# A change to a kernel

A Trainium2 kernel in Tile for eight cores. Each change is traced through the code before it is run; then its result is given, and at the end why.

## The reference

~~~python
import jax, jax.numpy as jnp
from jax import lax
import numpy as np
D_MODEL = 1024
BATCH = 1
SEQ = 512
DEPTH = 1
HEAD_DIM = 64
N_HEADS_SB = 8
N_HEADS_FOX = 8
D_SB = N_HEADS_SB * HEAD_DIM
D_FOX = N_HEADS_FOX * HEAD_DIM
D_MIX = D_SB + D_FOX
D_IN = 3 * D_SB + 3 * D_FOX + N_HEADS_FOX
D_FF = 2816
D_PLE = 256
BLOCK_Q = 128
EPS = 1e-6
FFN_RES_WEIGHT = 0.5
FORGET_BIAS_INIT = 3.0
kernel_name = "hybrid_stickbreak_fox_macaron_block"
def rms_norm(x, g):
    xf = x.astype(jnp.float32)
    y = xf * lax.rsqrt(jnp.mean(xf * xf, axis=-1, keepdims=True) + EPS)
    return (y * g.astype(jnp.float32)).astype(x.dtype)
def swiglu(h, w_gate, w_up, w_down):
    return (jax.nn.silu(h @ w_gate) * (h @ w_up)) @ w_down
def split_heads(t, n_heads):
    b, s, _ = t.shape
    return t.reshape(b, s, n_heads, HEAD_DIM).transpose(0, 2, 1, 3)
def merge_heads(t):
    b, h, s, d = t.shape
    return t.transpose(0, 2, 1, 3).reshape(b, s, h * d)
def stick_breaking_block(q_blk, k_pre, v_pre, q_start):
    n_q = q_blk.shape[2]
    n_k = k_pre.shape[2]
    z = jnp.einsum('bhqd,bhkd->bhqk', q_blk.astype(jnp.float32), k_pre.astype(jnp.float32)) * (HEAD_DIM ** -0.5)
    t_idx = q_start + jnp.arange(n_q)[:, None]
    s_idx = jnp.arange(n_k)[None, :]
    causal = s_idx < t_idx
    log_1m_beta = jnp.where(causal, jax.nn.log_sigmoid(-z), 0.0)
    tail = lax.cumsum(log_1m_beta, axis=3, reverse=True) - log_1m_beta
    a = jnp.where(causal, jnp.exp(jax.nn.log_sigmoid(z) + tail), 0.0)
    return jnp.einsum('bhqk,bhkd->bhqd', a, v_pre.astype(jnp.float32))
def forgetting_block(q_blk, k_pre, v_pre, fcum_q, fcum_k, q_start):
    n_q = q_blk.shape[2]
    n_k = k_pre.shape[2]
    logits = jnp.einsum('bhqd,bhkd->bhqk', q_blk.astype(jnp.float32), k_pre.astype(jnp.float32)) * (HEAD_DIM ** -0.5)
    logits = logits + fcum_q[..., :, None] - fcum_k[..., None, :]
    t_idx = q_start + jnp.arange(n_q)[:, None]
    s_idx = jnp.arange(n_k)[None, :]
    logits = jnp.where(s_idx <= t_idx, logits, -jnp.inf)
    w = jax.nn.softmax(logits, axis=-1)
    return jnp.einsum('bhqk,bhkd->bhqd', w, v_pre.astype(jnp.float32))
def token_mixer(h, w_in, b_forget, sb_group_g, fox_group_g, w_out):
    b, s, _ = h.shape
    proj = h @ w_in
    o = np.cumsum([0, D_SB, D_SB, D_SB, D_FOX, D_FOX, D_FOX, N_HEADS_FOX])
    q_sb = split_heads(proj[..., o[0]:o[1]], N_HEADS_SB)
    k_sb = split_heads(proj[..., o[1]:o[2]], N_HEADS_SB)
    v_sb = split_heads(proj[..., o[2]:o[3]], N_HEADS_SB)
    q_fx = split_heads(proj[..., o[3]:o[4]], N_HEADS_FOX)
    k_fx = split_heads(proj[..., o[4]:o[5]], N_HEADS_FOX)
    v_fx = split_heads(proj[..., o[5]:o[6]], N_HEADS_FOX)
    f_logit = proj[..., o[6]:o[7]].astype(jnp.float32) + b_forget.astype(jnp.float32)
    fcum = lax.cumsum(jax.nn.log_sigmoid(f_logit), axis=1).transpose(0, 2, 1)
    outs_sb, outs_fx = [], []
    for i in range(s // BLOCK_Q):
        s0 = i * BLOCK_Q
        s1 = s0 + BLOCK_Q
        outs_sb.append(stick_breaking_block(q_sb[:, :, s0:s1], k_sb[:, :, :s1], v_sb[:, :, :s1], s0))
        outs_fx.append(forgetting_block(q_fx[:, :, s0:s1], k_fx[:, :, :s1], v_fx[:, :, :s1],
                                        fcum[:, :, s0:s1], fcum[:, :, :s1], s0))
    o_sb = merge_heads(jnp.concatenate(outs_sb, axis=2))
    o_fx = merge_heads(jnp.concatenate(outs_fx, axis=2))
    merged = jnp.concatenate([rms_norm(o_sb, sb_group_g), rms_norm(o_fx, fox_group_g)], axis=-1)
    return merged.astype(h.dtype) @ w_out
def setup_float32(seed: int = 0) -> dict:
    key = jax.random.key(0)
    ks = iter(jax.random.split(key, 32))
    def dense(shape, fan_in):
        return jax.random.normal(next(ks), (DEPTH,) + shape, jnp.float32) * (fan_in ** -0.5)
    def gain(dim):
        return 1.0 + 0.02 * jax.random.normal(next(ks), (DEPTH, dim), jnp.float32)
    inp = {}
    inp["x"] = jax.random.normal(next(ks), (BATCH, SEQ, D_MODEL), jnp.float32)
    inp["p"] = jax.random.normal(next(ks), (DEPTH, BATCH, SEQ, D_PLE), jnp.float32)
    inp["ffn1_pre_g"] = gain(D_MODEL)
    inp["ffn1_w_gate"] = dense((D_MODEL, D_FF), D_MODEL)
    inp["ffn1_w_up"] = dense((D_MODEL, D_FF), D_MODEL)
    inp["ffn1_w_down"] = dense((D_FF, D_MODEL), D_FF)
    inp["ffn1_post_g"] = gain(D_MODEL)
    inp["mix_pre_g"] = gain(D_MODEL)
    inp["w_in"] = dense((D_MODEL, D_IN), D_MODEL)
    inp["b_forget"] = FORGET_BIAS_INIT + 0.5 * jax.random.normal(next(ks), (DEPTH, N_HEADS_FOX), jnp.float32)
    inp["sb_group_g"] = gain(D_SB)
    inp["fox_group_g"] = gain(D_FOX)
    inp["w_out"] = dense((D_MIX, D_MODEL), D_MIX)
    inp["mix_post_g"] = gain(D_MODEL)
    inp["ffn2_pre_g"] = gain(D_MODEL)
    inp["ffn2_w_gate"] = dense((D_MODEL, D_FF), D_MODEL)
    inp["ffn2_w_up"] = dense((D_MODEL, D_FF), D_MODEL)
    inp["ffn2_w_down"] = dense((D_FF, D_MODEL), D_FF)
    inp["ffn2_post_g"] = gain(D_MODEL)
    inp["ple_pre_g"] = gain(D_MODEL)
    inp["w_ple_gate"] = dense((D_MODEL, D_MODEL), D_MODEL)
    inp["w_ple_proj"] = dense((D_PLE, D_MODEL), D_PLE)
    inp["ple_post_g"] = gain(D_MODEL)
    return inp
def reference_float32(x, p, ffn1_pre_g, ffn1_w_gate, ffn1_w_up, ffn1_w_down, ffn1_post_g,
              mix_pre_g, w_in, b_forget, sb_group_g, fox_group_g, w_out, mix_post_g,
              ffn2_pre_g, ffn2_w_gate, ffn2_w_up, ffn2_w_down, ffn2_post_g,
              ple_pre_g, w_ple_gate, w_ple_proj, ple_post_g):
    for i in range(DEPTH):
        f1 = swiglu(rms_norm(x, ffn1_pre_g[i]), ffn1_w_gate[i], ffn1_w_up[i], ffn1_w_down[i])
        x = x + FFN_RES_WEIGHT * rms_norm(f1, ffn1_post_g[i])
        m = token_mixer(rms_norm(x, mix_pre_g[i]), w_in[i], b_forget[i],
                        sb_group_g[i], fox_group_g[i], w_out[i])
        x = x + rms_norm(m, mix_post_g[i])
        f2 = swiglu(rms_norm(x, ffn2_pre_g[i]), ffn2_w_gate[i], ffn2_w_up[i], ffn2_w_down[i])
        x = x + FFN_RES_WEIGHT * rms_norm(f2, ffn2_post_g[i])
        gate = jax.nn.sigmoid(rms_norm(x, ple_pre_g[i]) @ w_ple_gate[i])
        e = gate * (p[i] @ w_ple_proj[i])
        x = x + rms_norm(e, ple_post_g[i])
    return x
_drawn_inputs = setup_float32
def setup_float32(seed=0):
    import zlib
    import numpy as np
    out = dict(_drawn_inputs(seed))
    spreads = {}
    factors = {'ffn1_pre_g': 3.938,
     'ffn1_post_g': 5.565,
     'mix_pre_g': 3.333,
     'sb_group_g': 23.919,
     'fox_group_g': 24.442,
     'mix_post_g': 12.32,
     'ffn2_pre_g': 24.019,
     'ffn2_post_g': 37.685,
     'ple_pre_g': 33.9,
     'ple_post_g': 24.111}
    for name, (base, spread) in spreads.items():
        noise = np.random.default_rng([zlib.crc32(name.encode()), seed]).standard_normal(out[name].shape)
        drawn = base * np.exp(spread * noise) if base else spread * noise
        out[name] = __import__('jax').numpy.asarray(drawn.astype(out[name].dtype))
    for name, factor in factors.items():
        out[name] = (out[name] * factor).astype(out[name].dtype)
    return out
def setup_inputs():
    return {k: jnp.asarray(v).astype(jnp.bfloat16) for k, v in setup_float32(0).items()}
def reference(**inputs):
    out = reference_float32(**{k: v.astype(jnp.float32) for k, v in inputs.items()})
    return jax.tree.map(lambda v: v.astype(jnp.bfloat16), out)
~~~

## The kernel

This version passes the check below. Parts that the changes do not touch are left out, as marked.

~~~python
import concourse.bass as bass
from concourse import mybir
from concourse.libnrt import PhysicalAddress, get_dma_mask_from_physical, logical_to_physical_core_id
AF = mybir.ActivationFunctionType
ALU = mybir.AluOpType
BF = mybir.dt.bfloat16
F16 = mybir.dt.float16
F32 = mybir.dt.float32
EPS = 1e-6
ACT_SCALE = 2.0 ** -6
NEG = -1.0e30
AGC = ((0, 1), (1, 4), (4, 8))
RSC = ((0, 2), (2, 5), (5, 7), (7, 8))
LN_SET = "natural_log_exp_and_others"
def input_shard_spec():
    a = ("core_a", "core_b", "hbm")
    spec = {
        "p": (None, None, a, None),
        "b_forget": (None, a),
    }
    for n in ("ffn1", "ffn2"):
        spec[n + "_w_gate"] = (None, None, a)
        spec[n + "_w_up"] = (None, None, a)
        spec[n + "_w_down"] = (None, a, None)
    return spec
class Kernel:
    def __init__(self, tc, ins, outs, pool, pp):
        self.tc, self.nc, self.ins, self.out = tc, tc.nc, ins, outs[0]
        self.pool, self.pp = pool, pp
        self.n = 0
    def sb(self, shape, dt, name, tag=None):
        return self.pool.tile(shape, dt, name=name, tag=tag or name)
    def after(self, later, earlier):
        self.tc.add_manual_dep(
            later.ins,
            earlier.ins.name,
            mybir.DependencyInfo(mybir.DependencyClass.Sync, mybir.DependencyReason.DATA),
            reason="load order",
        )
    def mm(self, out, lhsT, rhs, start, stop, share=False):
        return self.nc.tensor.matmul(out, lhsT, rhs, start=start, stop=stop, skip_group_check=share)
    def buffers(self):
        sb = self.sb
        self.B = [self.pp.tile([128, 512], F32, name=f"bank{i}") for i in range(8)]
        self.rs = {}
        self.ag = {}
        for n in (1, 2):
            self.rs[n] = [sb([128, 8, b - a, 64], F16, f"rsin{n}_{a}") for a, b in RSC]
            self.ag[n] = [sb([128, b - a, 8, 64], F16, f"agin{n}_{a}") for a, b in AGC]
        self.oin = sb([128, 8, 64], F16, "oin")
        self.fin = sb([128, 8, 512], BF, "fin")
    def shared(self):
        t = self.rs[1] + self.ag[1] + [self.oin] + self.ag[2] + self.rs[2] + [self.fin]
        return [x[:] for x in t]
    def consts(self):
        nc, sb = self.nc, self.sb
        g = nc.gpsimd
        self.identb = sb([128, 128], BF, "identb")
        self.ident = sb([128, 128], F16, "ident")
        self.onesb = sb([128, 128], BF, "onesb")
        self.blkb = sb([128, 128], BF, "blkb")
        self.eps = sb([128, 1], F32, "eps")
        self.epss = sb([128, 1], F32, "epss")
        self.un = sb([128, 128], F16, "un")
        self.negones = sb([128, 128], F16, "negones")
        self.masksb = sb([128, 128], BF, "masksb")
        self.maskfx = sb([128, 128], BF, "maskfx")
        self.tri = sb([128, 512], BF, "tri")
        self.pair = sb([128, 128], F32, "pair")
        self.one32 = sb([1, 1], F32, "one32")
        nc.vector.memset(self.one32[:], 1.0)
        v = nc.vector
        v.memset(self.eps[:], EPS)
        v.memset(self.epss[:], EPS * ACT_SCALE * ACT_SCALE)
        self.wrm = sb([128, 512], BF, "wrm")
        self.twosb = sb([128, 128], BF, "twosb")
        v.memset(self.onesb[:], 1.0)
        v.memset(self.wrm[:], 0.0)
        v.memset(self.ident[:], 1.0)
        v.memset(self.twosb[:], 2.0)
        def sel(t, base, mult, step, op, fill, n=128):
            g.affine_select(out=t, in_=t, pattern=[[step, n]], compare_op=op, fill=fill, base=base, channel_multiplier=mult)
        sel(self.ident[:], 0, 1, -1, ALU.is_equal, 0.0)
        v.tensor_copy(self.identb[:], self.ident[:])
    def consts_late(self):
        nc = self.nc
        g, v = nc.gpsimd, nc.vector
        def sel(t, base, mult, step, op, fill, n=128):
            g.affine_select(out=t, in_=t, pattern=[[step, n]], compare_op=op, fill=fill, base=base, channel_multiplier=mult)
        g.memset(self.un[:], -1.0)
        sel(self.un[:], 0, 1, -1, ALU.is_ge, 0.0)
# ... lines 92 to 95 left out
        sel(self.maskfx[:], 0, 1, -1, ALU.is_ge, NEG)
        g.memset(self.tri[:], 1.0)
        sel(self.tri[:], 0, -1, 1, ALU.is_ge, 0.0, 512)
        g.memset(self.blkb[:], 0.0)
        g.memset(self.blkb[0:64, 0:64], 1.0)
        g.memset(self.blkb[64:128, 64:128], 1.0)
        g.memset(self.fin[:], 0.0)
        g.memset(self.pair[:], 0.0)
        for b in (-64, 0, 64):
            sel(self.pair[:], b, 1, -1, ALU.not_equal, 1.0 / 1024)
    def load_first(self):
        nc, sb, ins = self.nc, self.sb, self.ins
        x = ins["x"]
        self.x = [sb([128, 1024], BF, f"x{i}", f"early{i}") for i in range(4)]
        self.gpre = sb([8, 128], BF, "gpre")
        self.wg, self.wu, self.wd = {}, {}, {}
        def ldx(i, h=None, eng=None):
            c = slice(0, 1024) if h is None else slice(h * 512, h * 512 + 512)
            (eng or nc.sync).dma_start(out=self.x[i][:, c], in_=x[0, i * 128:(i + 1) * 128, c])
        ldx(0, 0)
# ... lines 116 to 124 left out
    def alloc_ffn(self, n):
        self.wg[n] = [self.sb([128, 2, 352], BF, f"wg{n}_{j}", f"wg{j}") for j in range(4)]
        self.wu[n] = [self.sb([128, 2, 352], BF, f"wu{n}_{j}", f"wu{j}") for j in range(4)]
        self.wd[n] = self.sb([128, 3, 1024], BF, f"wd{n}", "wd")
    def load_gu(self, n, j):
        nc = self.nc
        r = slice(j * 256, (j + 1) * 256)
        a = nc.sync.dma_start(out=self.wg[n][j][:], in_=self.ins[f"ffn{n}_w_gate"][0, r, :].rearrange("(k p) f -> p k f", p=128))
        nc.sync.dma_start(out=self.wu[n][j][:], in_=self.ins[f"ffn{n}_w_up"][0, r, :].rearrange("(k p) f -> p k f", p=128))
        return a
    def load_down(self, n):
        nc = self.nc
        w = self.ins[f"ffn{n}_w_down"]
        a = nc.sync.dma_start(out=self.wd[n][:, 0:2, :], in_=w[0, 0:256, :].rearrange("(k p) f -> p k f", p=128))
        nc.sync.dma_start(out=self.wd[n][0:96, 2, :], in_=w[0, 256:352, :])
        return a
    def load_small(self):
        nc, sb, ins = self.nc, self.sb, self.ins
# ... lines 143 to 151 left out
        self.pid = nc.sync.partition_id()
        nc.sync.dma_start(out=self.xo[:], in_=ins["x"][0, bass.ds(self.pid * 64, 64), :])
    def load_win(self):
        nc, sb, ins = self.nc, self.sb, self.ins
        self.wq = sb([128, 8, 384], BF, "wq")
        self.wf = sb([128, 8, 1], BF, "wf")
        w = ins["w_in"]
        for s, b in enumerate((0, 3, 1, 4, 2, 5)):
            nc.sync.dma_start(
                out=self.wq[:, :, s * 64:(s + 1) * 64],
                in_=w[0, :, bass.ds(self.pid * 64 + b * 512, 64)].rearrange("(k p) f -> p k f", p=128),
            )
        nc.sync.dma_start(out=self.wf[:], in_=w[0, :, bass.ds(self.pid + 3072, 1)].rearrange("(k p) f -> p k f", p=128))
    def load_wout(self, gate):
        nc = self.nc
        self.wo = self.sb([128, 8, 1024], BF, "wo")
        w = self.ins["w_out"]
        for h in range(2):
            for s in range(0, 8, 4):
                r = slice(h * 512 + s * 64, h * 512 + (s + 4) * 64)
                d = nc.sync.dma_start(
                    out=self.wo[h * 64:(h + 1) * 64, s:s + 4, :], in_=w[0, r, :].rearrange("(s p) n -> p s n", p=64)
                )
                if h == 0 and s == 0:
                    self.after(d, gate)
    def load_ple(self, gate):
        nc, sb, ins = self.nc, self.sb, self.ins
# ... lines 179 to 189 left out
    def load_pleg(self):
        nc, sb, ins = self.nc, self.sb, self.ins
        self.wpg = [sb([128, 1024], BF, f"wpg{k}", f"early{k}") for k in range(8)]
        for k in range(8):
            nc.sync.dma_start(out=self.wpg[k][:], in_=ins["w_ple_gate"][0, k * 128:(k + 1) * 128, :])
    def rstd(self, out, ss, scale, eps):
        nc = self.nc
        self.n += 1
        t = self.sb([128, ss.shape[1]], F32, f"ln{self.n}")
        nc.scalar.activation(t[:], ss, AF.Ln, bias=eps[:, 0:1], scale=scale)
        return nc.scalar.activation(out, t[:], AF.Exp, scale=-0.5)
    def warm(self, n, bank, cols=512):
        for _ in range(n):
            self.mm(self.B[bank][:, 0:cols], self.onesb[:], self.wrm[:, 0:cols], True, True)
    def prenorm_x(self):
        nc, B = self.nc, self.B
        self.hT = [self.sb([128, 8, 256], F16, f"hT{h}") for h in range(2)]
        self.gp = self.sb([128, 8], F32, "gp")
        self.xst = {}
        self.dg = [self.sb([128, 128], F16, f"dgx{i}") for i in range(4)]
# ... lines 210 to 232 left out
    def trans_x(self, half, kp, bank):
        st = self.B[bank]
        for i in range(2):
            for kk in range(2):
                k, c = kp * 2 + kk, kk * 256 + i * 128
                t = half * 2 + i
                self.mm(st[:, c:c + 128], self.x[t][:, k * 128:(k + 1) * 128], self.dg[t][:], True, True)
    def evac_x(self, half, kp, bank, eng):
        nc, st = self.nc, self.B[bank]
# ... lines 242 to 252 left out
    MS = ((0, 128), (128, 128), (256, 96))
    def gu(self, n, half, ks, rhs, ms=(0, 1, 2)):
        c = slice(half * 256, half * 256 + 256) if half is not None else slice(0, 512)
        for k in ks:
            for m in ms:
                o, w = self.MS[m]
                for t, bank in ((self.wg, m), (self.wu, 3 + m)):
                    self.mm(
                        self.B[bank][:w, c], t[n][k // 2][:, k % 2, o:o + w], rhs(k),
                        (k == 0) and half in (None, 0), k == 7, share=True,
                    )
    def silu(self, n, m):
        nc, B = self.nc, self.B
        o, w = self.MS[m]
        s = self.sb([128, 512], F16, f"silu{n}_{m}", f"silu{m}")
        nc.scalar.activation(s[:w, :], B[m][:w, :], AF.Silu)
        nc.vector.scalar_tensor_tensor(
            out=self.act[n][m][:w, :], in0=B[3 + m][:w, :], scalar=ACT_SCALE, in1=s[:w, :], op0=ALU.mult, op1=ALU.mult
        )
    DB = (6, 7, 0, 3, 1, 4, 2, 5)
    def down(self, n, cc, sem0):
        nc, B = self.nc, self.B
        def step(d, m):
            o, w = self.MS[m]
            self.mm(B[self.DB[d]][:], self.wd[n][:w, m, d * 128:(d + 1) * 128], self.act[n][m][:w, :], m == 0, m == 2)
        for d in range(6):
            for m in range(2):
                step(d, m)
        sd, c = None, 0
        for d in range(8):
            for m in range(2 if d < 6 else 0, 3):
                step(d, m)
            a, b = RSC[c]
            if d == a:
                sd = self.sb([128, 8, b - a, 64], F16, f"rsout{n}_{c}", f"rsout{c}")
            src = B[self.DB[d]][:].rearrange("p (s t) -> p s t", s=8)
            if d % 2 == 1:
                nc.scalar.copy(sd[:, :, d - a, :], src)
            else:
                nc.vector.tensor_copy(sd[:, :, d - a, :], src)
            if d == b - 1:
                k = cc.remote_dma_broadcast_einops(
                    self.rs[n][c][:], sd[:], remote_sem=cc.sems[sem0 + c], rearrange="R p S d t -> S p R d t"
                )
                cc.wait_inc(cc.sems[sem0 + c], k, acquire=[self.rs[n][c][:]])
                c += 1
    def chain_begin(self, tag, sf, st, gpost, gpp, gsq, xy):
        sb = self.sb
        return dict(
            tag=tag, sf=sf, st=st, gpost=gpost, gpp=gpp, gsq=gsq, xy=xy, first=True,
            u=sb([128, 8, 64], F16, f"u{tag}"),
            ug=sb([128, 8, 64], F16, f"ug{tag}"),
            sq=sb([128, 8, 64], BF, f"sq{tag}"),
            xu=sb([128, 8, 64], BF, f"xu{tag}"),
        )
    def chain_chunk(self, ch, f, k0, k1):
        nc = self.nc
        k = slice(k0, k1)
        n = k1 - k0
        f = f.rearrange("p (k t) -> p k t", k=n)
        def g(t):
            return t[:, k].unsqueeze(2).to_broadcast([128, n, 64])
        nc.scalar.activation(ch["sq"][:, k, :], f, AF.Square)
        nc.vector.tensor_mul(ch["xu"][:, k, :], f, ch["xy"][:, k, :])
        nc.vector.tensor_mul(ch["ug"][:, k, :], f, g(ch["gpp"]))
        for kk in range(k0, k1):
            nc.scalar.activation(ch["u"][:, kk, :], f[:, kk - k0, :], AF.Copy, scale=ch["gpost"][:, kk:kk + 1])
    def sums_f(self, ch, k0, k1):
        for kk in range(k0, k1):
            self.mm(ch["sf"][:, 0:64], self.onesb[:], ch["sq"][:, kk, :], kk == 0, kk == 7)
    def sums_s(self, ch, k0, k1):
        st = ch["st"]
        for kk in range(k0, k1):
            self.mm(st[:, 64:128], ch["gsq"][:, kk:kk + 1].to_broadcast([128, 128]), ch["sq"][:, kk, :], kk == 0, kk == 7, share=True)
        for kk in range(k0, k1):
            self.mm(st[:, 128:192], self.twosb[:], ch["xu"][:, kk, :], False, kk == 7, share=True)
    def chain_end(self, ch, eps, xg, s0, send):
        nc, sb, tag, st = self.nc, self.sb, ch["tag"], ch["st"]
        v = nc.vector
        r = sb([128, 64], F16, f"r{tag}")
        self.rstd(r[:], ch["sf"][:, 0:64], 1.0 / 1024, eps)
        q = [sb([128, 64], F32, f"q{tag}{i}") for i in range(4)]
        w = sb([128, 8, 64], F16, f"w{tag}")
        def wr(a, b):
            v.tensor_mul(w[:, a:b, :], ch["ug"][:, a:b, :], r[:].unsqueeze(1).to_broadcast([128, b - a, 64]))
        v.tensor_mul(q[0][:], st[:, 64:128], r[:])
        wr(0, 1)
        v.tensor_add(q[1][:], q[0][:], st[:, 128:192])
        wr(1, 2)
        v.tensor_mul(q[2][:], q[1][:], r[:])
        wr(2, 4)
        v.tensor_add(q[3][:], q[2][:], s0[:])
        r1 = sb([128, 64], F16, f"rn{tag}")
        self.rstd(r1[:], q[3][:], 1.0 / 1024, self.eps)
        wr(4, 8)
        v.tensor_add(w[:, 0:4, :], w[:, 0:4, :], xg[:, 0:4, :])
        v.tensor_add(w[:, 4:8, :], w[:, 4:8, :], xg[:, 4:8, :])
        h = sb([128, 8, 64], F16, f"h{tag}")
        for i, (a, b) in enumerate(AGC):
            v.tensor_mul(h[:, a:b, :], w[:, a:b, :], r1[:].unsqueeze(1).to_broadcast([128, b - a, 64]))
            send(i, h[:, a:b, :])
        return r, q[3]
    def chain_x(self, ch, r, x):
        nc, sb, tag = self.nc, self.sb, ch["tag"]
        v = nc.vector
        t = sb([128, 8, 64], F16, f"t{tag}")
        xn = sb([128, 8, 64], F32, f"x{tag}")
        v.tensor_mul(t[:], ch["u"][:], r[:].unsqueeze(1).to_broadcast([128, 8, 64]))
        v.tensor_add(xn[:], t[:], x[:])
        return xn
    def times(self, name, x, g, scale=1.0):
        t = self.sb([128, 8, 64], F16, name)
        self.nc.vector.scalar_tensor_tensor(
            out=t[:], in0=x[:], scalar=scale, in1=g.unsqueeze(2).to_broadcast([128, 8, 64]), op0=ALU.mult, op1=ALU.mult
        )
        return t
    def gate_mm(self, out, src, ks):
        for k in ks:
            for h in range(2):
                self.mm(
                    out[h * 64:(h + 1) * 64, :], src[:, k, :], self.wpg[k][:, h * 512:(h + 1) * 512], k == 0, k == 7, share=True
                )
    def back(self, src, dst):
        for k in range(8):
            h = k // 4
            self.mm(dst[h * 64:(h + 1) * 64, (k % 4) * 128:(k % 4 + 1) * 128], src[:, k, :], self.ident[:], True, True)
    def reduce_rs(self, n, c, bank):
        a, b = RSC[c]
        w = (b - a) * 64
        for R in range(8):
            self.mm(self.B[bank][:, 0:w], self.ident[:], self.rs[n][c][:, R, :, :], R == 0, R == 7)
        return self.B[bank][:, 0:w]
    def gather(self, cc, n, i, src, sem):
        k = cc.remote_dma_broadcast_einops(self.ag[n][i][:], src, remote_sem=cc.sems[sem], repeat="R p k t -> S p k R t")
        cc.wait_inc(cc.sems[sem], k, acquire=[self.ag[n][i][:]])
    def hk(self, n, k):
        for i, (a, b) in enumerate(AGC):
            if a <= k < b:
                return self.ag[n][i][:, k - a, :, :].rearrange("p r t -> p (r t)")
    def qkv(self):
        nc, B, sb = self.nc, self.B, self.sb
        def qk(k):
            h = self.hk(1, k)
            self.mm(B[0][:], self.wq[:, k, 0:128], h, k == 0, k == 7)
            self.mm(B[1][:], self.wq[:, k, 128:256], h, k == 0, k == 7)
        def vf(k):
            h = self.hk(1, k)
            for i in range(4):
                bank, o = B[2 + i // 2], (i % 2) * 129
                first = k == 0 and i % 2 == 0
                self.mm(bank[:, o:o + 128], h[:, i * 128:(i + 1) * 128], self.wq[:, k, 256:384], first, k == 7, share=True)
                self.mm(bank[:, o + 128:o + 129], h[:, i * 128:(i + 1) * 128], self.wf[:, k, :], False, k == 7, share=True)
        for k in range(4):
            qk(k)
            vf(k)
        for k in range(4, 8):
            qk(k)
        for k in range(4, 8):
            vf(k)
        self.q = sb([128, 512], F16, "q")
        self.k = sb([128, 512], F16, "k")
        self.v = sb([128, 4, 128], F16, "v")
        nc.scalar.mul(self.q[:], B[0][:], 0.125)
        nc.vector.tensor_copy(self.k[:], B[1][:])
        spf = sb([128, 4], F32, "spf")
        for i in range(2):
            fv = B[2 + i][:, 0:258].rearrange("p (i c) -> p i c", i=2)
            nc.scalar.activation(spf[:, 2 * i:2 * i + 2], fv[:, :, 128], AF.Softplus, bias=self.negb[:], scale=-1.0)
        fhi = sb([128, 4], BF, "fhi")
        flo = sb([128, 4], BF, "flo")
        nc.vector.tensor_copy(fhi[:], spf[:])
        nc.vector.tensor_sub(flo[:], spf[:], fhi[:])
        self.fhl = (fhi, flo)
        for i in range(2):
            fv = B[2 + i][:, 0:258].rearrange("p (i c) -> p i c", i=2)
            nc.vector.tensor_copy(self.v[:, 2 * i:2 * i + 2, :], fv[:, :, 0:128])
    def attention(self):
        nc, B, sb = self.nc, self.B, self.sb
# ... lines 431 to 439 left out
        L = [B[2][:, 256:384], B[2][:, 0:256], B[1][:, 0:384], B[0][:, 0:512]]
# ... lines 441 to 444 left out
        def logits(i):
            self.mm(L[i], q[64:128, i * 128:(i + 1) * 128], k[64:128, 0:(i + 1) * 128], i != 0, False, share=True)
            self.mm(L[i][:, i * 128:(i + 1) * 128], self.identb[:], self.maskfx[:], False, True, share=True)
        def un(j):
            for jj in range(3, j, -1):
                self.mm(z[j][:, (jj - j) * 128:], self.negones[:], sp[jj][:], False, False, share=True)
            self.mm(z[j], self.un[:], sp[j][:], False, True, share=True)
# ... lines 452 to 454 left out
        for i in (2, 1, 0):
            logits(i)
        nl, nm, P, ssum = [None] * 4, [None] * 4, [None] * 4, [None] * 4
        for i in (3, 2, 1, 0):
            w = (i + 1) * 128
            nl[i] = sb([128, w], F32, f"nl{i}")
            nm[i] = sb([128, 1], F32, f"nm{i}")
            nc.vector.tensor_tensor_reduce(
                out=nl[i][:], in0=L[i], in1=cb[:, 0:w], scale=-1.0, scalar=3.0e38, op0=ALU.add, op1=ALU.min, accum_out=nm[i][:]
            )
        for j in (1, 0):
            un(j)
        dg = {}
        a = [sb([128, 512 - j * 128], F16, f"a{j}") for j in range(4)]
        def aexp(j):
            nc.scalar.activation(a[j][:], z[j], AF.Exp)
        aexp(3)
        aexp(2)
        for i in (3, 2, 1, 0):
            w = (i + 1) * 128
            P[i] = sb([128, w], F16, f"P{i}")
            ssum[i] = sb([128, 1], F32, f"ssum{i}")
            nc.scalar.activation(P[i][:], nl[i][:], AF.Exp, bias=nm[i][:], scale=-1.0, accum_out=ssum[i][:])
        aexp(1)
        aexp(0)
        osb, ofx = B[3][0:64, :], B[7][64:128, :]
        so = sb([128, 8, 64], F16, "so")
        PT = sb([128, 4, 512], F16, "PT")
        def norm(i):
            rc = sb([128, 1], F32, f"rc{i}")
            dg[i] = sb([128, 128], F16, f"dg{i}")
            nc.vector.reciprocal(rc[:], ssum[i][:])
            nc.vector.tensor_scalar_mul(dg[i][:], self.ident[:], rc[:])
            for j in range(i + 1):
                self.mm(L[i][:, j * 128:(j + 1) * 128], P[i][:, j * 128:(j + 1) * 128], dg[i][:], True, True)
        def back(i, eng):
            src = L[i].rearrange("p (j c) -> p j c", c=128)
            dst = PT[:, 0:i + 1, i * 128:(i + 1) * 128]
            if eng is nc.scalar:
                nc.scalar.copy(dst, src)
            else:
                nc.vector.tensor_copy(dst, src)
        def pv(i):
            for j in range(i + 1):
                self.mm(ofx[:, i * 128:(i + 1) * 128], v[:, j, 64:128], PT[:, j, i * 128:(i + 1) * 128], j == 0, j == i)
        norm(3)
        norm(2)
        back(3, nc.vector)
        norm(1)
        back(2, nc.vector)
        norm(0)
        pv(3)
        back(1, nc.scalar)
        back(0, nc.vector)
        pv(2)
        for j in range(4):
            self.mm(osb[:, j * 128:512], v[:, j, 0:64], a[j][:], j == 0, j == 3)
        nc.scalar.copy(so[0:64].rearrange("p s t -> p (s t)"), osb)
        pv(1)
        pv(0)
        nc.vector.tensor_copy(so[64:128].rearrange("p s t -> p (s t)"), ofx)
        return so
    def group_norm(self):
        nc, B, sb = self.nc, self.B, self.sb
        ss = B[7][:, 0:64]
        sq = sb([128, 8, 64], BF, "sqo")
        w = sb([128, 8, 64], F16, "wo_")
        nc.scalar.activation(sq[:, 0:4, :], self.oin[:, 0:4, :], AF.Square)
        nc.vector.tensor_mul(sq[:, 4:8, :], self.oin[:, 4:8, :], self.oin[:, 4:8, :])
        for kk in range(8):
            self.mm(ss, self.blkb[:], sq[:, kk, :], kk == 0, kk == 7)
        nc.vector.tensor_mul(w[:], self.oin[:], self.gg.unsqueeze(2).to_broadcast([128, 8, 64]))
        r = sb([128, 64], F16, "ro")
        self.rstd(r[:], ss, 1.0 / 512, self.eps)
        mg = sb([128, 8, 64], F16, "mg")
        for h in range(2):
            k = slice(h * 4, h * 4 + 4)
            nc.vector.tensor_mul(mg[:, k, :], w[:, k, :], r[:].unsqueeze(1).to_broadcast([128, 4, 64]))
        self.mg = mg
    def mix_out(self, c, bank):
        m = self.B[bank][:, 0:128]
        for dd in range(2):
            d = c * 2 + dd
            for s in range(8):
                self.mm(
                    m[:, dd * 64:dd * 64 + 64], self.wo[:, s, d * 128:(d + 1) * 128], self.mg[:, s, :],
                    s == 0 and dd == 0, s == 7, share=True,
                )
        return m
    def run(self, cc):
        nc, B, sb = self.nc, self.B, self.sb
        A, V = nc.scalar, nc.vector
# ... lines 547 to 572 left out
        def hA(k):
            return self.hT[0][:, k, :]
        def hB(k):
            return self.hT[1][:, k, :]
# ... lines 577 to 592 left out
        g1post, gmpre, gmpost, g2pre, g2post, gppre = (gt[:, i * 8:(i + 1) * 8] for i in range(6))
        for t in (g1post, g2post):
            V.tensor_scalar_mul(t, t, 0.5)
        gpp = [sb([128, 8], F32, f"gpp{i}") for i in range(3)]
        for t, a, b, f in zip(gpp, (g1post, gmpost, g2post), (gmpre, g2pre, gppre), (1.0, 1.0, 0.5)):
            V.scalar_tensor_tensor(out=t[:], in0=a, scalar=f, in1=b, op0=ALU.mult, op1=ALU.mult)
        gph = sb([128, 8], F32, "gph")
# ... lines 600 to 611 left out
        xg = sb([128, 8, 64], F16, "xg0")
        V.tensor_mul(xg[:], xT[:], gmpre.unsqueeze(2).to_broadcast([128, 8, 64]))
        xy = sb([128, 8, 64], F16, "xy0")
        V.tensor_mul(xy[:], xT[:], g1post.unsqueeze(2).to_broadcast([128, 8, 64]))
        self.gu(1, 1, (3,), hB)
        self.gu(1, 1, (4, 5, 6, 7), hB, (0,))
# ... lines 618 to 626 left out
        nc.scalar.preload_act_table_set(LN_SET)
        self.down(1, cc, 0)
        redb = (6, 0, 1, 7)
        ch = self.chain_begin("f1", B[2], B[3], g1post, gpp[0], gs[:, 0:8], xy)
        for c in range(4):
            f = self.reduce_rs(1, c, redb[c])
            self.chain_chunk(ch, f, *RSC[c])
            if c == 1:
                self.sums_f(ch, *RSC[0])
                self.sums_s(ch, *RSC[0])
        self.sums_f(ch, 2, 8)
        self.sums_s(ch, 2, 8)
        self.warm(14, 4)
        r, s0 = self.chain_end(ch, self.epss, xg, s0, lambda i, h: self.gather(cc, 1, i, h, 4 + i))
        gate = nc.scalar.preload_act_table(AF.Softplus)
        x1 = self.chain_x(ch, r, xT)
        x16 = sb([128, 8, 64], F16, "x16")
        nc.scalar.copy(x16[:], x1[:])
        xg = self.times("xg1", x1, g2pre)
        xy = self.times("xy1", x1, gmpost)
        xgp = self.times("xgp", x1, gppre, 0.5)
        self.qkv()
        self.alloc_ffn(2)
        self.load_wout(gate)
        self.load_ple(gate)
        for j in range(4):
            self.load_gu(2, j)
        self.load_down(2)
        so = self.attention()
        k = cc.remote_dma_broadcast_einops(self.oin[:], so[:], remote_sem=cc.sems[7], rearrange="R p S t -> S p R t")
        cc.wait_inc(cc.sems[7], k, acquire=[self.oin[:]])
        pT = sb([128, 2, 64], BF, "pT")
        for j in range(2):
            self.mm(B[1][:, j * 64:(j + 1) * 64], self.prow[:, j * 128:(j + 1) * 128], self.identb[0:64, 0:64], True, True)
        V.tensor_copy(pT[:], B[1][:, 0:128].rearrange("p (j t) -> p j t", j=2))
        self.gate_mm(B[6], xgp, range(8))
        pas = sb([128, 512], F32, "pas", "junk1")
        x2T = sb([128, 512], F32, "x2T", "junk0")
        ppg = sb([128, 512], F32, "ppg")
        self.group_norm()
        A.copy(pas[:], B[6][:])
        for j in range(2):
            for h in range(2):
                self.mm(B[0][h * 64:(h + 1) * 64, :], pT[:, j, :], self.wpp[:, j, h * 512:(h + 1) * 512], j == 0, j == 1, share=True)
        self.back(x16, B[1])
        V.tensor_scalar_mul(ppg[:], B[0][:], 0.5)
        A.copy(x2T[:], B[1][:])
        ch = self.chain_begin("m2", B[0], B[1], gmpost, gpp[1], gs[:, 16:24], xy)
        mb = (4, 5, 2, 3)
        for c in range(4):
            m = self.mix_out(c, mb[c])
            self.chain_chunk(ch, m, c * 2, c * 2 + 2)
        ugp = sb([128, 8, 64], F16, "ugp")
        for k in range(8):
            A.activation(ugp[:, k, :], ch["u"][:, k, :], AF.Copy, scale=gph[:, k:k + 1])
        self.sums_f(ch, 0, 8)
        self.sums_s(ch, 0, 8)
        self.gate_mm(B[6], ugp, range(8))
        self.back(ch["u"], B[7])
        self.warm(2, 2)
        r, s2 = self.chain_end(ch, self.eps, xg, s0, lambda i, h: self.gather(cc, 2, i, h, 8 + i))
        for h in range(2):
            self.mm(B[2][h * 64:(h + 1) * 64, 0:1], r[0:1, :], self.ident[0:1, 0:1], h == 0, True, share=True)
            self.mm(B[2][h * 64:(h + 1) * 64, 1:2], s2[0:1, :], self.one32[0:1, 0:1], False, True, share=True)
        rs2 = sb([128, 2], F32, "rs2T")
        A.copy(rs2[:], B[2][:, 0:2])
        nc.scalar.preload_act_table(AF.Silu)
        x2 = self.chain_x(ch, r, x1)
        xy = self.times("xy2", x2, g2post)
        V.scalar_tensor_tensor(out=pas[:], in0=B[6][:], scalar=rs2[:, 0:1], in1=pas[:], op0=ALU.mult, op1=ALU.add)
        V.scalar_tensor_tensor(out=x2T[:], in0=B[7][:], scalar=rs2[:, 0:1], in1=x2T[:], op0=ALU.mult, op1=ALU.add)
        s2T = sb([128, 1], F32, "s2T")
        V.tensor_scalar(out=s2T[:], in0=rs2[:, 1:2], scalar1=1.0 / 1024, scalar2=EPS, op0=ALU.mult, op1=ALU.add)
        def h2(k):
            return self.hk(2, k)
        self.gu(2, None, (0, 1, 2, 3), h2)
        for m in range(3):
            self.gu(2, None, (4, 5, 6, 7), h2, (m,))
            self.silu(2, m)
        nc.scalar.preload_act_table_set("exp_and_others")
        self.down(2, cc, 11)
        pb, ut, st, s1p = B[3], B[5], B[1], B[7]
        st2 = sb([128, 8, 2], BF, "st2")
        V.memset(st2[:], 1.0 / 1024)
        V.tensor_scalar_mul(st2[:, :, 1], gs[:, 32:40], 1.0 / 1024)
        two = sb([128, 1], BF, "two")
        V.memset(two[:], 2.0 / 1024)
        mhalf = sb([128, 1], F32, "mhalf")
        V.memset(mhalf[:], -0.5)
        def rpow(out, ms):
            nc.gpsimd.tensor_tensor(out=out, in0=ms, in1=mhalf[:], op=ALU.pow)
        ch = self.chain_begin("f3", None, None, g2post, gpp[2], None, xy)
        redb = (6, 0, 4, 2)
        def sums(a, b):
            for k in range(a, b):
                for h in range(2):
                    o = st[h * 64:(h + 1) * 64]
                    self.mm(o[:, 0:2], ch["sq"][:, k, :], st2[:, k, :], k == 0, k == 7, share=True)
            for k in range(a, b):
                for h in range(2):
                    o = s1p[h * 64:(h + 1) * 64]
                    self.mm(o[:, 0:1], ch["xu"][:, k, :], two[:], k == 0, k == 7, share=True)
        for c in range(4):
            f = self.reduce_rs(2, c, redb[c])
            self.chain_chunk(ch, f, *RSC[c])
            if c == 1:
                sums(0, 2)
                self.gate_mm(pb, ch["ug"], range(0, 2))
        sums(2, 8)
        self.gate_mm(pb, ch["ug"], range(2, 8))
        self.back(ch["u"], ut)
        sc = sb([128, 3], F32, "scp")
        V.tensor_scalar_add(sc[:, 0:1], st[:, 0:1], EPS * ACT_SCALE * ACT_SCALE)
        V.tensor_copy(sc[:, 1:2], st[:, 1:2])
        V.tensor_copy(sc[:, 2:3], s1p[:, 0:1])
        r = sb([128, 1], F32, "rf3")
        rpow(r[:], sc[:, 0:1])
        q = [sb([128, 1], F32, f"qp{i}") for i in range(2)]
        V.scalar_tensor_tensor(out=q[0][:], in0=sc[:, 1:2], scalar=r[:], in1=sc[:, 2:3], op0=ALU.mult, op1=ALU.add)
        V.scalar_tensor_tensor(out=q[1][:], in0=q[0][:], scalar=r[:], in1=s2T[:], op0=ALU.mult, op1=ALU.add)
        r3 = sb([128, 1], F32, "r3p")
        rpow(r3[:], q[1][:])
        ty = sb([128, 2, 512], F32, "ty", "hT0")
        xe = sb([128, 2, 512], F32, "xe", "hT1")
        t, y, x3, e = ty[:, 0, :], ty[:, 1, :], xe[:, 0, :], xe[:, 1, :]
        H = [slice(h * 256, h * 256 + 256) for h in range(2)]
        for c in H:
            V.scalar_tensor_tensor(out=t[:, c], in0=pb[:, c], scalar=r[:], in1=pas[:, c], op0=ALU.mult, op1=ALU.add)
            nc.scalar.activation(y[:, c], t[:, c], AF.Tanh, scale=r3[:])
        ej = sb([128, 512], F32, "ej", "junk1")
        e2 = sb([128, 512], BF, "e2")
        es = sb([128, 2], F32, "es2")
        for h, c in enumerate(H):
            V.scalar_tensor_tensor(out=e[:, c], in0=y[:, c], scalar=1.0, in1=ppg[:, c], op0=ALU.add, op1=ALU.mult)
            nc.scalar.activation(e2[:, c], e[:, c], AF.Square, accum_out=es[:, h:h + 1])
        V.scalar_tensor_tensor(out=x3, in0=ut[:], scalar=r[:], in1=x2T[:], op0=ALU.mult, op1=ALU.add)
        V.tensor_mul(ej[:], e, self.gpo[:])
        for h in range(2):
            self.mm(B[0][:, 0:1], self.pair[:], es[:, h:h + 1], h == 0, h == 1)
        em = sb([128, 1], F32, "em")
        V.tensor_scalar_add(em[:], B[0][:, 0:1], EPS)
        re = sb([128, 1], F32, "re")
        rpow(re[:], em[:])
        fo = sb([128, 512], BF, "fo")
        for c in H:
            V.scalar_tensor_tensor(out=fo[:, c], in0=ej[:, c], scalar=re[:], in1=x3[:, c], op0=ALU.mult, op1=ALU.add)
        self.collect(cc, fo, H)
    def collect(self, cc, fo, H):
        nc, tc = self.nc, self.tc
        for i, c in enumerate(H):
            sem = cc.sems[15 + i]
            for arm in tc.SwitchCoreId([mybir.EngineType.Pool], n=512):
                rank = arm.logical % 8
                base = arm.logical - rank
                phys = [logical_to_physical_core_id(base + q, arm.node_id_4, trn_type="TRN2") for q in range(8)]
                dst = PhysicalAddress.from_phys(phys[0], node_id=arm.node_id_4)
                cc.remote_dma(
                    self.fin[:, rank, c], fo[:, c], remote_sem=sem, pid=dst.pnc, routing_id=dst.rid,
                    dma_engine_mask=get_dma_mask_from_physical(phys[rank], phys[0]),
                )
                if rank == 0:
                    total = sum(bin(get_dma_mask_from_physical(p, phys[0])).count("1") for p in phys)
                    cc.wait_inc(sem, total, acquire=[self.fin[:]])
        for c in H:
            for h, eng in ((0, nc.sync), (1, nc.scalar)):
                eng.dma_start(
                    out=self.out[0, :, h * 512 + c.start:h * 512 + c.stop].rearrange("(r t) c -> t r c", t=64),
                    in_=self.fin[h * 64:(h + 1) * 64, :, c],
                )
def kernel(tc, ins, outs):
    with tc.sbuf_pool(name="sb", bufs=1) as pool, tc.psum_pool(name="ps", bufs=1) as pp:
        k = Kernel(tc, ins, outs, pool, pp)
        k.buffers()
        with tc.manual_schedule():
            with tc.collective(replica_groups=[list(range(8))], shared_outs=k.shared(), sems=17) as cc:
                k.run(cc)
~~~

## The check

Each version is built for the chip and then run in the instruction-level simulator with its race detector on. The run must end, and the outputs must be finite and agree with the reference within bounds. A version can fail by a data race, a semaphore race, a deadlock, NaN or inf, wrong values, a read of memory that it has not written, or a refusal by the build. The simulator fills memory that was never written with NaN and refuses most reads of bytes that still belong to an earlier tile. Tile gives a tile its slot at its first write; tiles of one tag take their slots in the order in which the code first writes them, while other ready work may be reordered; a deadlock over slots is found when the kernel is built. The race detector takes semaphore waits and drains, with what follows from them, as order. Queue order serves between TensorE's matmuls and transposes, except in the row-tile case below; on another engine it does not order a compute instruction's write after an earlier compute instruction's read, whatever the distance. It also counts as data races, when nothing orders them, two engines on one PSUM bank and 32-partition quadrant, reads included; two matmuls from different row tiles of one tiling mode into one bank and quadrant; and two Pool instructions in which different Q7 cores both read or both write the same 16 partitions, the cores being counted from each operand's start partition. A wait on an engine's compute instruction covers its earlier compute instructions. Most reads of SBUF or PSUM bytes last written under another tensor's name are refused, padding included.

## Change 1, to the kernel above

~~~diff
--- before.py
+++ after.py
@@ -48,9 +48,9 @@
             self.rs[n] = [sb([128, 8, b - a, 64], F16, f"rsin{n}_{a}") for a, b in RSC]
             self.ag[n] = [sb([128, b - a, 8, 64], F16, f"agin{n}_{a}") for a, b in AGC]
         self.oin = sb([128, 8, 64], F16, "oin")
-        self.fin = sb([128, 8, 512], BF, "fin")
+        self.fin = [sb([128, 8, 256], BF, f"fin{i}") for i in range(2)]
     def shared(self):
-        t = self.rs[1] + self.ag[1] + [self.oin] + self.ag[2] + self.rs[2] + [self.fin]
+        t = self.rs[1] + self.ag[1] + [self.oin] + self.ag[2] + self.rs[2] + self.fin
         return [x[:] for x in t]
     def consts(self):
         nc, sb = self.nc, self.sb
@@ -99,7 +99,8 @@
         g.memset(self.blkb[:], 0.0)
         g.memset(self.blkb[0:64, 0:64], 1.0)
         g.memset(self.blkb[64:128, 64:128], 1.0)
-        g.memset(self.fin[:], 0.0)
+        for t in self.fin:
+            g.memset(t[:], 0.0)
         g.memset(self.pair[:], 0.0)
         for b in (-64, 0, 64):
             sel(self.pair[:], b, 1, -1, ALU.not_equal, 1.0 / 1024)
@@ -298,25 +299,29 @@
                 c += 1
     def chain_begin(self, tag, sf, st, gpost, gpp, gsq, xy):
         sb = self.sb
-        return dict(
-            tag=tag, sf=sf, st=st, gpost=gpost, gpp=gpp, gsq=gsq, xy=xy, first=True,
+        ch = dict(
+            tag=tag, sf=sf, st=st, gpost=gpost, gpp=gpp, gsq=gsq, xy=xy,
             u=sb([128, 8, 64], F16, f"u{tag}"),
-            ug=sb([128, 8, 64], F16, f"ug{tag}"),
             sq=sb([128, 8, 64], BF, f"sq{tag}"),
             xu=sb([128, 8, 64], BF, f"xu{tag}"),
         )
+        if gpp is not None:
+            ch["ug"] = sb([128, 8, 64], F16, f"ug{tag}")
+        return ch
+    def scaled(self, out, f, g, k0, k1):
+        n = k1 - k0
+        k = slice(k0, k1)
+        self.nc.vector.tensor_mul(out[:, k, :], f.rearrange("p (k t) -> p k t", k=n), g[:, k].unsqueeze(2).to_broadcast([128, n, 64]))
     def chain_chunk(self, ch, f, k0, k1):
         nc = self.nc
         k = slice(k0, k1)
-        n = k1 - k0
-        f = f.rearrange("p (k t) -> p k t", k=n)
-        def g(t):
-            return t[:, k].unsqueeze(2).to_broadcast([128, n, 64])
-        nc.scalar.activation(ch["sq"][:, k, :], f, AF.Square)
-        nc.vector.tensor_mul(ch["xu"][:, k, :], f, ch["xy"][:, k, :])
-        nc.vector.tensor_mul(ch["ug"][:, k, :], f, g(ch["gpp"]))
-        for kk in range(k0, k1):
-            nc.scalar.activation(ch["u"][:, kk, :], f[:, kk - k0, :], AF.Copy, scale=ch["gpost"][:, kk:kk + 1])
+        fk = f.rearrange("p (k t) -> p k t", k=k1 - k0)
+        nc.scalar.activation(ch["sq"][:, k, :], fk, AF.Square)
+        if ch["gpp"] is None:
+            self.scaled(ch["u"], f, ch["gpost"], k0, k1)
+        nc.vector.tensor_mul(ch["xu"][:, k, :], fk, ch["xy"][:, k, :])
+        if ch["gpp"] is not None:
+            self.scaled(ch["ug"], f, ch["gpp"], k0, k1)
     def sums_f(self, ch, k0, k1):
         for kk in range(k0, k1):
             self.mm(ch["sf"][:, 0:64], self.onesb[:], ch["sq"][:, kk, :], kk == 0, kk == 7)
@@ -366,11 +371,15 @@
             out=t[:], in0=x[:], scalar=scale, in1=g.unsqueeze(2).to_broadcast([128, 8, 64]), op0=ALU.mult, op1=ALU.mult
         )
         return t
+    def scale_pleg(self, g):
+        self.wpgs = [t[:].bitcast(F16) for t in self.wpg]
+        for k in range(8):
+            self.nc.vector.tensor_scalar_mul(self.wpgs[k], self.wpg[k][:], g[:, k:k + 1])
     def gate_mm(self, out, src, ks):
         for k in ks:
             for h in range(2):
                 self.mm(
-                    out[h * 64:(h + 1) * 64, :], src[:, k, :], self.wpg[k][:, h * 512:(h + 1) * 512], k == 0, k == 7, share=True
+                    out[h * 64:(h + 1) * 64, :], src[:, k, :], self.wpgs[k][:, h * 512:(h + 1) * 512], k == 0, k == 7, share=True
                 )
     def back(self, src, dst):
         for k in range(8):
@@ -477,6 +486,7 @@
             nc.scalar.activation(P[i][:], nl[i][:], AF.Exp, bias=nm[i][:], scale=-1.0, accum_out=ssum[i][:])
         aexp(1)
         aexp(0)
+        T = [B[0][:, 0:128], *L[1:]]
         osb, ofx = B[3][0:64, :], B[7][64:128, :]
         so = sb([128, 8, 64], F16, "so")
         PT = sb([128, 4, 512], F16, "PT")
@@ -486,9 +496,9 @@
             nc.vector.reciprocal(rc[:], ssum[i][:])
             nc.vector.tensor_scalar_mul(dg[i][:], self.ident[:], rc[:])
             for j in range(i + 1):
-                self.mm(L[i][:, j * 128:(j + 1) * 128], P[i][:, j * 128:(j + 1) * 128], dg[i][:], True, True)
+                self.mm(T[i][:, j * 128:(j + 1) * 128], P[i][:, j * 128:(j + 1) * 128], dg[i][:], True, True)
         def back(i, eng):
-            src = L[i].rearrange("p (j c) -> p j c", c=128)
+            src = T[i].rearrange("p (j c) -> p j c", c=128)
             dst = PT[:, 0:i + 1, i * 128:(i + 1) * 128]
             if eng is nc.scalar:
                 nc.scalar.copy(dst, src)
@@ -499,17 +509,17 @@
                 self.mm(ofx[:, i * 128:(i + 1) * 128], v[:, j, 64:128], PT[:, j, i * 128:(i + 1) * 128], j == 0, j == i)
         norm(3)
         norm(2)
+        norm(1)
         back(3, nc.vector)
-        norm(1)
+        norm(0)
         back(2, nc.vector)
-        norm(0)
-        pv(3)
         back(1, nc.scalar)
         back(0, nc.vector)
+        pv(3)
+        for j in (3, 2, 1, 0):
+            self.mm(osb[:, j * 128:512], v[:, j, 0:64], a[j][:], j == 3, j == 0, share=True)
+        nc.scalar.copy(so[0:64].rearrange("p s t -> p (s t)"), osb)
         pv(2)
-        for j in range(4):
-            self.mm(osb[:, j * 128:512], v[:, j, 0:64], a[j][:], j == 0, j == 3)
-        nc.scalar.copy(so[0:64].rearrange("p s t -> p (s t)"), osb)
         pv(1)
         pv(0)
         nc.vector.tensor_copy(so[64:128].rearrange("p s t -> p (s t)"), ofx)
@@ -636,6 +646,8 @@
                 self.sums_s(ch, *RSC[0])
         self.sums_f(ch, 2, 8)
         self.sums_s(ch, 2, 8)
+        for c in range(4):
+            self.scaled(ch["u"], B[redb[c]][:, 0:(RSC[c][1] - RSC[c][0]) * 64], g1post, *RSC[c])
         self.warm(14, 4)
         r, s0 = self.chain_end(ch, self.epss, xg, s0, lambda i, h: self.gather(cc, 1, i, h, 4 + i))
         gate = nc.scalar.preload_act_table(AF.Softplus)
@@ -644,7 +656,7 @@
         nc.scalar.copy(x16[:], x1[:])
         xg = self.times("xg1", x1, g2pre)
         xy = self.times("xy1", x1, gmpost)
-        xgp = self.times("xgp", x1, gppre, 0.5)
+        self.scale_pleg(gph)
         self.qkv()
         self.alloc_ffn(2)
         self.load_wout(gate)
@@ -659,7 +671,7 @@
         for j in range(2):
             self.mm(B[1][:, j * 64:(j + 1) * 64], self.prow[:, j * 128:(j + 1) * 128], self.identb[0:64, 0:64], True, True)
         V.tensor_copy(pT[:], B[1][:, 0:128].rearrange("p (j t) -> p j t", j=2))
-        self.gate_mm(B[6], xgp, range(8))
+        self.gate_mm(B[6], x16, range(8))
         pas = sb([128, 512], F32, "pas", "junk1")
         x2T = sb([128, 512], F32, "x2T", "junk0")
         ppg = sb([128, 512], F32, "ppg")
@@ -669,21 +681,19 @@
             for h in range(2):
                 self.mm(B[0][h * 64:(h + 1) * 64, :], pT[:, j, :], self.wpp[:, j, h * 512:(h + 1) * 512], j == 0, j == 1, share=True)
         self.back(x16, B[1])
-        V.tensor_scalar_mul(ppg[:], B[0][:], 0.5)
+        A.mul(ppg[:], B[0][:], 0.5)
         A.copy(x2T[:], B[1][:])
         ch = self.chain_begin("m2", B[0], B[1], gmpost, gpp[1], gs[:, 16:24], xy)
         mb = (4, 5, 2, 3)
         for c in range(4):
             m = self.mix_out(c, mb[c])
             self.chain_chunk(ch, m, c * 2, c * 2 + 2)
-        ugp = sb([128, 8, 64], F16, "ugp")
-        for k in range(8):
-            A.activation(ugp[:, k, :], ch["u"][:, k, :], AF.Copy, scale=gph[:, k:k + 1])
         self.sums_f(ch, 0, 8)
         self.sums_s(ch, 0, 8)
-        self.gate_mm(B[6], ugp, range(8))
+        for c in range(4):
+            self.scaled(ch["u"], B[mb[c]][:, 0:128], gmpost, c * 2, c * 2 + 2)
         self.back(ch["u"], B[7])
-        self.warm(2, 2)
+        self.gate_mm(B[6], ch["u"], range(8))
         r, s2 = self.chain_end(ch, self.eps, xg, s0, lambda i, h: self.gather(cc, 2, i, h, 8 + i))
         for h in range(2):
             self.mm(B[2][h * 64:(h + 1) * 64, 0:1], r[0:1, :], self.ident[0:1, 0:1], h == 0, True, share=True)
@@ -715,7 +725,7 @@
         V.memset(mhalf[:], -0.5)
         def rpow(out, ms):
             nc.gpsimd.tensor_tensor(out=out, in0=ms, in1=mhalf[:], op=ALU.pow)
-        ch = self.chain_begin("f3", None, None, g2post, gpp[2], None, xy)
+        ch = self.chain_begin("f3", None, None, g2post, None, None, xy)
         redb = (6, 0, 4, 2)
         def sums(a, b):
             for k in range(a, b):
@@ -731,9 +741,11 @@
             self.chain_chunk(ch, f, *RSC[c])
             if c == 1:
                 sums(0, 2)
-                self.gate_mm(pb, ch["ug"], range(0, 2))
+            if c == 2:
+                self.gate_mm(pb, ch["u"], range(0, 2))
+        self.gate_mm(pb, ch["u"], range(2, 5))
         sums(2, 8)
-        self.gate_mm(pb, ch["ug"], range(2, 8))
+        self.gate_mm(pb, ch["u"], range(5, 8))
         self.back(ch["u"], ut)
         sc = sb([128, 3], F32, "scp")
         V.tensor_scalar_add(sc[:, 0:1], st[:, 0:1], EPS * ACT_SCALE * ACT_SCALE)
@@ -756,10 +768,13 @@
         ej = sb([128, 512], F32, "ej", "junk1")
         e2 = sb([128, 512], BF, "e2")
         es = sb([128, 2], F32, "es2")
+        def x3_half(c):
+            V.scalar_tensor_tensor(out=x3[:, c], in0=ut[:, c], scalar=r[:], in1=x2T[:, c], op0=ALU.mult, op1=ALU.add)
+        x3_half(H[0])
         for h, c in enumerate(H):
             V.scalar_tensor_tensor(out=e[:, c], in0=y[:, c], scalar=1.0, in1=ppg[:, c], op0=ALU.add, op1=ALU.mult)
             nc.scalar.activation(e2[:, c], e[:, c], AF.Square, accum_out=es[:, h:h + 1])
-        V.scalar_tensor_tensor(out=x3, in0=ut[:], scalar=r[:], in1=x2T[:], op0=ALU.mult, op1=ALU.add)
+        x3_half(H[1])
         V.tensor_mul(ej[:], e, self.gpo[:])
         for h in range(2):
             self.mm(B[0][:, 0:1], self.pair[:], es[:, h:h + 1], h == 0, h == 1)
@@ -773,25 +788,23 @@
         self.collect(cc, fo, H)
     def collect(self, cc, fo, H):
         nc, tc = self.nc, self.tc
-        for i, c in enumerate(H):
-            sem = cc.sems[15 + i]
-            for arm in tc.SwitchCoreId([mybir.EngineType.Pool], n=512):
-                rank = arm.logical % 8
-                base = arm.logical - rank
-                phys = [logical_to_physical_core_id(base + q, arm.node_id_4, trn_type="TRN2") for q in range(8)]
-                dst = PhysicalAddress.from_phys(phys[0], node_id=arm.node_id_4)
-                cc.remote_dma(
-                    self.fin[:, rank, c], fo[:, c], remote_sem=sem, pid=dst.pnc, routing_id=dst.rid,
-                    dma_engine_mask=get_dma_mask_from_physical(phys[rank], phys[0]),
-                )
-                if rank == 0:
-                    total = sum(bin(get_dma_mask_from_physical(p, phys[0])).count("1") for p in phys)
-                    cc.wait_inc(sem, total, acquire=[self.fin[:]])
-        for c in H:
+        sems = cc.sems[15:17]
+        for arm in tc.SwitchCoreId([mybir.EngineType.Pool], n=512):
+            rank = arm.logical % 8
+            base = arm.logical - rank
+            phys = [logical_to_physical_core_id(base + q, arm.node_id_4, trn_type="TRN2") for q in range(8)]
+            masks = [get_dma_mask_from_physical(p, phys[0]) for p in phys]
+            dst = PhysicalAddress.from_phys(phys[0], node_id=arm.node_id_4)
+            for t, c, sem in zip(self.fin, H, sems):
+                cc.remote_dma(t[:, rank, :], fo[:, c], remote_sem=sem, pid=dst.pnc, routing_id=dst.rid, dma_engine_mask=masks[rank])
+            if rank == 0:
+                for t, sem in zip(self.fin, sems):
+                    cc.wait_inc(sem, sum(bin(m).count("1") for m in masks), acquire=[t[:]])
+        for t, c in zip(self.fin, H):
             for h, eng in ((0, nc.sync), (1, nc.scalar)):
                 eng.dma_start(
                     out=self.out[0, :, h * 512 + c.start:h * 512 + c.stop].rearrange("(r t) c -> t r c", t=64),
-                    in_=self.fin[h * 64:(h + 1) * 64, :, c],
+                    in_=t[h * 64:(h + 1) * 64],
                 )
 def kernel(tc, ins, outs):
     with tc.sbuf_pool(name="sb", bufs=1) as pool, tc.psum_pool(name="ps", bufs=1) as pp:
~~~

### Trace

1. The diff, in order.
   - `buffers`/`shared`/`consts_late`: `fin` becomes two `[128, 8, 256]` BF tiles, 4096 bytes per partition each, each set to zero by Pool.
   - `chain_begin`/`scaled`/`chain_chunk`: the `ug` tile becomes optional. `u` moves from ScalarE copies to a VectorE multiply.
   - `scale_pleg`/`gate_mm`: `wpg[k]` is rescaled in place, viewed as F16 under `wpgs`.
   - Attention: `T[0]` is `B[0][:, 0:128]`. The norm/back order changes, and the `osb` sum runs j = 3..0.
   - Chain f1: `u` is computed late from banks 6, 0, 1, 7. `x16` replaces `xgp`.
   - Chain m2: `ppg` goes to ScalarE, `ugp` goes, `u` comes late from banks 4, 5, 2, 3, `warm(2, 2)` goes.
   - Chain f3: `gpp` is None, and `gate_mm` uses `u` in pieces 0-2, 2-5, 5-8.
   - `x3` is split in halves.
   - `collect`: one switch sends both halves on semaphores 15 and 16.

2. `fin` bytes. Old: 8·512·2 = 8192. New: 2·4096. `xgp`, `ugp` and the f3 `ug` tile go, so space shrinks. `self.rs[2] + self.fin` joins lists, and `shared` takes `x[:]` of each. Both memsets start at partition 0, so each Q7 core keeps its own 16 partitions in both.

3. `chain_begin` returns no `first` key; no printed line reads it. `chain_end` reads `ch["ug"]`, and it is called only for f1 and m2, which pass `gpp[0]` and `gpp[1]`. f3 never calls it. `scaled` has one PSUM input (`f`) and one broadcast SBUF input, with an F16 output in SBUF. The Trainium skill's PSUM page allows VectorE at most one PSUM tensor input, so the operands are legal.

4. f1 late `u`: do the banks still hold the sums? `reduce_rs` writes 6, 0, 1, 7 with widths 128, 192, 128, 64, and the new slices `(RSC[c][1] - RSC[c][0]) * 64` give the same widths. `sums_f` writes B[2], `sums_s` B[3], `warm(14, 4)` B[4]. The next writer of B[0] and B[1] is `qkv`, later in the code and on the same bank tiles, so the generated wait holds it. The four chunks fill k 0-2, 2-5, 5-7, 7-8 of `u` before `chain_x` reads it.

5. `scale_pleg`: what is read and written? Each `tensor_scalar_mul` reads 1024 BF elements and writes 1024 F16 elements at the same addresses. Input and output coincide exactly rather than being shifted, so each position is read for the result that lands there; the partial-overlap hazard of the two-port mode needs a shift. `bitcast` keeps the same tile, so the DMA before, the write and the later matmul reads are tracked under one name. The scalar is a `[128, 1]` F32 pointer.
   Is `wpg` loaded by then? `self.wpg` is assigned in `load_pleg`, whose call is in omitted code. `load_ple`, called after `qkv`, has an omitted body as well. No printed line puts the load after the new use, so this stays unseen.

6. Is the gain right? The old gate term used `x1*gppre*0.5` plus `r` times `u*gph`. For those two to be parts of one normalised gate input, `gph` must be half of `gppre`. The new form uses `x16 @ (wpg*gph)` and `u @ (wpg*gph)`: the same products. For f3, the old `ug` carried `g2post*0.5*gppre` (with `g2post` already halved); now `u` carries `g2post` and the weight carries `gph`. Equal. Weights near 0.03·17 fit F16 well, and rounding is finer than BF. `u` in f3 was F16 before with the same value. All `gate_mm` calls now feed a source without the gain, so none applies it twice.

7. Attention `T`: `L[3]` is all of B[0], and `T[0]` its first 128 columns. Order: norm(3) writes B[0], norm(2) B[1], norm(1) B[2][:, 0:256], then `back(3, nc.vector)` reads B[0]. norm(0) then overwrites B[0][:, 0:128].
   Could norm(0) destroy `T[3]` before its copy? The read precedes it in code on the same bank tile, so PE waits for VectorE.
   Is there a cycle? `back(3)` needs norm(3); on VectorE it stands behind the reciprocal and `dg` of 1, which need only `ssum[1]`. `dg[0]` follows `back(3)`. Nothing earlier needs norm(0), so there is none.
   norm(1) overwrites B[2], where `L[0]` and `L[1]` lie; both were read by the `nl` reductions before `P`. Then `back(1, nc.scalar)` reads B[2] while `back(0, nc.vector)` reads B[0]: different banks.

8. The reversed `osb` sum. j = 3 with start clears the bits of B[3] over quadrants 0 and 1 and writes columns 384:512. j = 2 covers 256:512: columns 256:384 have clear bits and are overwritten, 384:512 add. j = 1 covers 128:512 and j = 0 all 512, likewise. The Trainium skill's PSUM page states exactly this per-column overwrite or add. Widths 128, 256, 384, 512 match `a[j]`, and `share=True` skips the group check. Every column is written before the ScalarE copy. The pv groups are in B[7], quadrants 2 and 3; each completes before the next start, so clearing bits costs nothing.

9. m2. `mix_out` leaves 128 columns in banks 4, 5, 2, 3. `sums` write B[0] and B[1]. The removed `warm(2, 2)` would have written bank 2. Now the next write of B[2] is the `rs2` transpose after `chain_end`, tracked against the VectorE reads. `A.mul(ppg[:], B[0][:], 0.5)` reads PSUM and writes F32 SBUF, legal on ScalarE; the first `sums_f` into B[0] waits for it. `u` is full before `back` and `gate_mm`. B[6] was copied to `pas` before the restart at k = 0.

10. f3. `redb` is 6, 0, 4, 2; `pb` B[3], `ut` B[5], `st` B[1], `s1p` B[7]. c = 0 and 1 fill `u` 0-4. At c = 2 the gate runs k 0-1, start at k = 0; after the loop k 2-4, sums 2-7, then k 5-7 with stop at 7. Each k occurs once, and the sums use other banks, so no start falls inside the `pb` group. ScalarE `sq` and VectorE reads of one chunk bank are serialised by the bank tracking.

11. `x3` halves. `ty` is first written by `t`, then `xe` by `x3_half(H[0])`: each has its own tag, whose earlier `hT` tenant is long read. Both halves are written before `fo`. `ej`, tag `junk1`, is still written after the last read of `pas`.

12. `collect`. `t[:, rank, :]` and `fo[:, c]` are both `[128, 256]`. In rank 0's arm both sends precede both waits; other arms only send, so no wait blocks a send that it needs. Each semaphore has one payload type and the full mask total. `acquire` names both tiles, and the output reads, `[64, 8, 256]`, match the rearranged `out`. Two sends within one arm of `n=512` is a builder capacity that no printed line limits more tightly.

13. Weighing: the riskiest new access is norm(0) into `B[0][:, 0:128]`, closed by `back(3, nc.vector)` standing before it on the same tile. Next is the in-place `wpg` rescale, closed by equal addresses and one tile name. What remains open is the unseen place of `load_pleg` and the larger switch arm. No step found a fault, so the forecast is a pass.

Verdict before the run: it passes the check (chance of passing: 84 in 100).

### Result

The version gave wrong values.

~~~text
AssertionError: relative error 1.488956e+02 > 2e-2
assert 148.89563887418632 < 0.02
~~~

## Trying a fix

The message gives only a relative error, 1.488956e+02, against the bound 2e-2. Deleting `self.warm(2, 2)` set it off. In the `rs2` transposes only the h = 0 write of `r` into B[2] starts, which clears the written-bits of partitions 0-63 alone. For h = 1 both writes run with start False. `mix_out(2, 2)` left B[2] columns 0 and 1 filled with their bits set, so `r` and `s2` are added to those sums. `warm(2, 2)` had overwritten them with zeros, `self.wrm` being zero. `rs2[64:128]` then scales `pas` and `x2T` wrongly and feeds `s2T`. A repair can clear the bits of partitions 64-127; starting each half's first write does that without the warm-up. The other printed two-half groups start in each half.

~~~diff
--- before.py
+++ after.py
@@ -697,5 +697,5 @@
         r, s2 = self.chain_end(ch, self.eps, xg, s0, lambda i, h: self.gather(cc, 2, i, h, 8 + i))
         for h in range(2):
-            self.mm(B[2][h * 64:(h + 1) * 64, 0:1], r[0:1, :], self.ident[0:1, 0:1], h == 0, True, share=True)
+            self.mm(B[2][h * 64:(h + 1) * 64, 0:1], r[0:1, :], self.ident[0:1, 0:1], True, True, share=True)
             self.mm(B[2][h * 64:(h + 1) * 64, 1:2], s2[0:1, :], self.one32[0:1, 0:1], False, True, share=True)
         rs2 = sb([128, 2], F32, "rs2T")
~~~

With start in both halves, column 0 is overwritten and column 1, its bit just cleared, is overwritten by the `s2` write that follows. The h = 1 start reaches only partitions 64-127, and the h = 0 results are already complete, so nothing is lost. No instruction, byte or wait is added. What remains is a second fault hidden by the wrong values: the gain in `gph` and the place of `load_pleg` rest on left-out lines, though both look consistent. Chance of passing: 91 in 100.

The patched version passed the check.

The run confirms that starting the h = 1 half removes the wrong values and that nothing behind them breaks the check; the patched version was not run on a chip. The patch cures the fault and keeps the warm-up deleted, with no order added. One phrase is loose enough to mislead: "scales `pas` and `x2T` wrongly". `rs2[:, 0:1]` scales `B[6]` and `B[7]`, whose products are added into those tiles. No other printed place needs mending.

## Why change 1 failed

The rule is in the Trainium skill's PSUM page: a first matmul clears bits only in the quadrants that it writes, and one without it adds where the bit is set. Before the change no start in the `rs2` transposes reached the h = 1 half either. The warm-up's own start had cleared the bits of the whole bank, and its write had set them again with zeros as the data, so adding to them gave the right values. A chip would be harmed too, giving wrong numbers and no error.

The trace in hindsight. Step 9 failed. It noted that the removed `warm(2, 2)` "would have written bank 2" and that the next write is the `rs2` transpose, "tracked against the VectorE reads". It tested order only and assumed that warming carried no data.

Two printed lines would have shown otherwise: `v.memset(self.wrm[:], 0.0)`, and `h == 0` as the start of a matmul into `[h * 64:(h + 1) * 64, 0:1]`. Step 8 applied the per-column rule to `osb`, where j = 3 starts every quadrant used, but step 9 did not reuse it.

Step 12 spoke of waits that might block a send. `cc.wait_inc` in its default form executes nothing and holds no engine; later accesses to the acquired buffers wait. Its conclusion of no blocking stands.

To carry over. When a warm-up or dummy matmul is removed, find the next matmul into that bank and check, for every 32-partition quadrant it writes, that a start reaches that quadrant first, that the bits of the columns written there are clear, or that the old data in them is zero. The same holds for the writes that follow it in that bank.
